# A change to a kernel

A Trainium2 kernel in Tile. Each change is traced through the code before it is run; then its result is given, and at the end why.

## The inputs

From the reference program:

~~~python
D_MODEL = 2048
BATCH = 1
SEQ = 256
DEPTH = 1
GRID_W = 64
PLE_DIM = 256
D_ATTN = D_MODEL // 2
D_CONV = D_MODEL - D_ATTN
N_HEADS = 8
HEAD_DIM = D_ATTN // N_HEADS
N_CONV_GROUPS = 8
CONV_W = 3
WIN_ROWS_MAX = 8
WIN_COLS = 16
D_FF = 5632
RMS_EPS = 1e-6
D_IN = 3 * D_ATTN + 3 * D_CONV
kernel_name = 'hybrid_natten_shortconv_macaron_block'
_first_inputs = setup_inputs
_narrow_inputs = setup_inputs
~~~

The reference program's inputs, by name, type and shape:

~~~text
x: float32 [1, 256, 2048]
p: float32 [1, 1, 256, 256]
ffn1_norm: float32 [1, 2048]
ffn1_wg: float32 [1, 2048, 5632]
ffn1_wu: float32 [1, 2048, 5632]
ffn1_wd: float32 [1, 5632, 2048]
mix_norm: float32 [1, 2048]
w_in: float32 [1, 2048, 6144]
rpb: float32 [1, 8, 15, 31]
conv_w: float32 [1, 3, 1024]
conv_b: float32 [1, 1024]
attn_out_norm: float32 [1, 1024]
conv_out_norm: float32 [1, 1024]
w_out: float32 [1, 2048, 2048]
ffn2_norm: float32 [1, 2048]
ffn2_wg: float32 [1, 2048, 5632]
ffn2_wu: float32 [1, 2048, 5632]
ffn2_wd: float32 [1, 5632, 2048]
ple_norm: float32 [1, 2048]
ple_w_gate: float32 [1, 2048, 2048]
ple_w_proj: float32 [1, 256, 2048]
final_norm: float32 [2048]
~~~

## The kernel

This version passes the check below. Parts that the changes do not touch are left out, as marked.

~~~python
from collections import deque
from contextlib import ExitStack
from functools import partial
import concourse.bass as bass
import concourse.tile as tile
from concourse import mybir
from concourse.masks import make_identity
from concourse._compat import with_exitstack
F32 = mybir.dt.float32
F32R = mybir.dt.float32r
BF16 = mybir.dt.bfloat16
AF = mybir.ActivationFunctionType
ALU = mybir.AluOpType
AX = mybir.AxisListType
PSUM = bass.MemoryType.PSUM
P = 128
D = 2048
DFF = 5632
KT = D // P
NC = D // 512
SEQ = 256
EPS = 1e-6
SCALE = 128.0 ** -0.5
NWARM = 9
COL = dict(ffn1=0, mix=16, ffn2=32, ple=48, attn=64, conv=72, cb=80, cw=88)
NCOL = 112
@with_exitstack
def block_kernel(ctx, tc, x, xT, pT, cols, fin, bias, mask,
                 wg1, ws1, wu1, wd1, win, wout, wg2, ws2, wu2, wd2, wpg, wpp, out):
    nc = tc.nc
    cpool = ctx.enter_context(tc.tile_pool(name="const", bufs=1))
    wpool = ctx.enter_context(tc.tile_pool(name="weights", bufs=1))
    work = ctx.enter_context(tc.tile_pool(name="work", bufs=2))
    small = ctx.enter_context(tc.tile_pool(name="small", bufs=4))
    psum = ctx.enter_context(tc.tile_pool(name="psum", bufs=2, space=PSUM))
    def act(out, in_, func=AF.Copy, **kw):
        nc.scalar.activation(out=out, in_=in_, func=func, **kw)
    stt = nc.vector.scalar_tensor_tensor
    tt = nc.vector.tensor_tensor
    def f(ap):
        return ap.bitcast(F32)
    col = cpool.tile([P, NCOL], F32, name="col")
    nc.sync.dma_start(out=col, in_=cols)
    ident = cpool.tile([P, P], F32, name="ident")
    make_identity(nc, ident)
    warm = cpool.tile([P, 1], F32, name="warm")
    nc.gpsimd.memset(warm, 1.0)
    act(warm, warm, AF.Silu)
    warm2 = work.tile([P, 512], BF16, tag="junk", name="warm2", bufs=1)
    nc.vector.memset(warm2, 0.0)
    wps = psum.tile([P, 512], F32, tag="tr", name="warm_ps")
    for i in range(NWARM):
        nc.tensor.matmul(wps, lhsT=warm2[:, 0:P], rhs=warm2, start=i == 0, stop=i == NWARM - 1)
    mhalf = cpool.tile([P, 8], F32, name="mhalf")
    nc.gpsimd.memset(mhalf, -0.5)
    h = [cpool.tile([P, D], F32, name=f"h{t}") for t in range(2)]
    aTh = [cpool.tile([P, 4, SEQ], F32R, name=f"aTh{c}") for c in range(4)]
    aTl = [cpool.tile([P, 4, SEQ], F32R, name=f"aTl{c}") for c in range(4)]
    banks = dict(wide=True, unit=0, tr=0)
    def tr_ps(name):
        banks["tr"] += 1
        tag = "pb" if banks["wide"] and banks["tr"] % 2 else "tr"
        return psum.tile([P, 512], F32, tag=tag, name=name)
    def unit_ps(name):
        banks["unit"] += 1
        tag = "pa" if banks["wide"] and banks["unit"] % 2 else "mm"
        return [psum.tile([P, 512], F32, tag=tag, name=f"{name}_{t}") for t in range(2)]
    def big(j, name):
        return (work.tile([P, 4, SEQ], F32R, tag=f"gh{j}", name=name + "h", bufs=1),
                work.tile([P, 4, SEQ], F32R, tag=f"gl{j}", name=name + "l", bufs=1))
    def wk(name):
        return work.tile([P, 512], F32, tag="wk", name=name, bufs=WK)
    WK = 10
    def raw_tile(name):
        return wpool.tile([P, 1024], F32, tag="raw", name=f"raw_{name}", bufs=8)
    def fetch(src, name):
        raw = raw_tile(name)
        nc.sync.dma_start(out=raw, in_=src)
        return raw
    def split(raw, name, parts=1):
        hi = wpool.tile([P, 1024], F32R, tag="whi", name=f"whi_{name}", bufs=5)
        lo = wpool.tile([P, 1024], F32R, tag="wlo", name=f"wlo_{name}", bufs=5)
        n = 1024 // parts
        for i in range(parts):
            sl = slice(i * n, (i + 1) * n)
            act(hi[:, sl], raw[:, sl])
            tt(out=lo[:, sl], in0=raw[:, sl], in1=f(hi[:, sl]), op=ALU.subtract)
        return hi, lo
    def mm3(ps, xh, xl, wh, wl, first, last):
        nc.tensor.matmul(ps, lhsT=xh, rhs=wh, start=first, stop=False)
        nc.tensor.matmul(ps, lhsT=xh, rhs=wl, start=False, stop=False)
        nc.tensor.matmul(ps, lhsT=xl, rhs=wh, start=False, stop=last)
    queue = deque()
    def pump(n=1):
        for _ in range(min(n, len(queue))):
            queue.popleft()()
    def pieces(w, n, name, lhs, flush_at=None, starting=False, hook=None, out=None):
        ps = unit_ps(name)
        if out is not None:
            out["pg"] = ps
        ng = 4 if flush_at is not None else len(lhs)
        for g in range(ng):
            if g == flush_at:
                pump(len(queue))
            if hook is not None:
                hook(g)
            xh, xl = lhs[g]
            for s in range(2):
                nm = f"{name}_{g}_{s}"
                src = w[n, g][:, s * 1024:(s + 1) * 1024]
                if starting:
                    raw = raw_tile(nm)
                    m = 1 if g == 0 else 2
                    for i in range(0, 2, m):
                        load_xT(g, 2 * s + i, m)
                        isl = slice(i * 512, (i + m) * 512)
                        nc.sync.dma_start(out=raw[:, isl], in_=src[:, isl])
                else:
                    raw = fetch(src, nm)
                hi, lo = split(raw, nm, 2 if starting else 1)
                for j in range(2):
                    k = s * 2 + j
                    kk = g * 4 + k
                    for t in range(2):
                        tsl = slice(t * P, (t + 1) * P)
                        mm3(ps[t], xh[:, k, tsl], xl[:, k, tsl],
                            hi[:, j * 512:(j + 1) * 512], lo[:, j * 512:(j + 1) * 512],
                            kk == 0, kk == ng * 4 - 1)
                pump()
                yield
        return ps
    def unit(*a, **kw):
        g = pieces(*a, **kw)
        while True:
            try:
                next(g)
            except StopIteration as e:
                return e.value
    aT = list(zip(aTh, aTl))
    def split_ps(ps, hi, lo):
        act(hi, ps)
        tt(out=lo, in0=ps, in1=f(hi), op=ALU.subtract)
    stats = {}
    nslot = {}
    def square_stat(which, i, t, o=None, n=512):
        if o is None:
            o = i * 512
        if (which, t) not in stats:
            stats[which, t] = small.tile([P, 5], F32, tag=f"ss{t}", name=f"ss_{which}_{t}", bufs=2)
            nslot[which, t] = 0
        nslot[which, t] += 1
        junk = work.tile([P, 512], F32, tag="junk", name=f"junk_{which}_{i}_{t}", bufs=1)
        act(junk[:, 0:n], h[t][:, o:o + n], AF.Square, accum_out=stats[which, t][:, i:i + 1])
    def rstd_of(which, only=None):
        nm = f"{which}_{only}"
        tsel = (0, 1) if only is None else (only,)
        n = len(tsel)
        s = small.tile([P, n], F32, tag="sm", name=f"sm_{nm}")
        for i, t in enumerate(tsel):
            nc.vector.tensor_reduce(out=s[:, i:i + 1], in_=stats[which, t][:, 0:nslot[which, t]],
                                    op=ALU.add, axis=AX.X)
        s2 = small.tile([P, n], F32, tag="sm2", name=f"sm2_{nm}")
        nc.vector.tensor_scalar(out=s2, in0=s, scalar1=1.0 / D, scalar2=EPS,
                                op0=ALU.mult, op1=ALU.add)
        r = small.tile([P, n], F32, tag="rstd", name=f"rstd_{nm}", bufs=4)
        nc.gpsimd.tensor_tensor(out=r, in0=s2, in1=mhalf[:, 0:n], op=ALU.pow)
        return r
    def next_aT(which, c, p):
        ps = tr_ps(f"trh_{which}_{c}_{p}")
        for kk in range(2):
            k = p * 2 + kk
            for t in range(2):
                nc.tensor.transpose(ps[:, kk * 256 + t * P:kk * 256 + (t + 1) * P],
                                    h[t][:, c * 512 + k * P:c * 512 + (k + 1) * P], ident)
        for kk in range(2):
            k = p * 2 + kk
            g = col[:, COL[which] + c * 4 + k:COL[which] + c * 4 + k + 1]
            act(aTh[c][:, k, :], ps[:, kk * 256:(kk + 1) * 256], scale=g)
            stt(out=aTl[c][:, k, :], in0=ps[:, kk * 256:(kk + 1) * 256], scalar=g,
                in1=f(aTh[c][:, k, :]), op0=ALU.mult, op1=ALU.subtract)
    def finish_chunk(which, c):
        for p in range(2):
            queue.append(partial(next_aT, which, c, p))
        if which == "ffn2" and c < 2:
            queue.append(partial(factors, which, c))
        for t in range(2):
            square_stat(which, c, t)
    xraw = {}
    def load_xT(c, k0, n):
        if c not in xraw:
            xraw[c] = work.tile([P, 4, SEQ], F32, tag="y", name=f"xT_{c}", bufs=2)
        raw = xraw[c]
        nc.sync.dma_start(out=raw[:, k0:k0 + n, :],
                          in_=xT[c].rearrange("p (k s) -> p k s", k=4)[:, k0:k0 + n, :])
        for k in range(k0, k0 + n):
            g = col[:, c * 4 + k:c * 4 + k + 1]
            act(aTh[c][:, k, :], raw[:, k, :], scale=g)
            stt(out=aTl[c][:, k, :], in0=raw[:, k, :], scalar=g, in1=f(aTh[c][:, k, :]),
                op0=ALU.mult, op1=ALU.subtract)
    def load_x(g):
        if g in (1, 2):
            t = g - 1
            nc.sync.dma_start(out=h[t], in_=x[t * P:(t + 1) * P, :])
            for c in range(4):
                square_stat("ffn1", c, t)
    def transpose_pair(z, p, name):
        ps = tr_ps(f"{name}_{p}")
        for kk in range(2):
            for t in range(2):
                nc.tensor.transpose(ps[:, kk * 256 + t * P:kk * 256 + (t + 1) * P],
                                    z[t][:, (p * 2 + kk) * P:(p * 2 + kk + 1) * P], ident)
        return ps.rearrange("p (k s) -> p k s", k=2)
    def pair_major(z, p, name, dst):
        hi, lo = dst
        tp = transpose_pair(z, p, name)
        split_ps(tp, hi[:, 2 * p:2 * p + 2, :], lo[:, 2 * p:2 * p + 2, :])
    SF = []
    homes = dict(ffn1=("v", "g2", "g3", "y"), ffn2=("v", "y", "g2", "g3"))
    pairs = dict(v=("vh", "vl"), y=("y", "y"), g2=("gh2", "gl2"), g3=("gh3", "gl3"))
    def factors(nm, c, raw=None):
        if c == 0:
            del SF[:]
        tags = pairs[homes[nm][c]]
        sh, sl = [work.tile([P, 4, 2, P], F32R, tag=tags[i], name=f"{nm}s{'hl'[i]}{c}",
                            bufs=2 if tags[i] == "y" else 1) for i in range(2)]
        SF.append((sh, sl))
        a = raw_tile(f"{nm}sa{c}")
        if raw is None:
            tt(out=a, in0=f(aTh[c].rearrange("p k s -> p (k s)")),
               in1=f(aTl[c].rearrange("p k s -> p (k s)")), op=ALU.add)
        else:
            for k in range(4):
                act(a[:, k * SEQ:(k + 1) * SEQ], raw[:, k, :],
                    scale=col[:, c * 4 + k:c * 4 + k + 1])
        a = a.rearrange("p (k e t s) -> p k e t s", k=2, e=2, t=2)
        v = raw_tile(f"{nm}sv{c}").rearrange("p (i k s) -> p i k s", i=4, k=2)
        tt(out=v[:, 0], in0=a[:, :, 0, 1], in1=a[:, :, 1, 1], op=ALU.subtract)
        tt(out=v[:, 2], in0=a[:, :, 0, 1], in1=a[:, :, 0, 0], op=ALU.subtract)
        tt(out=v[:, 1], in0=a[:, :, 1, 1], in1=v[:, 2], op=ALU.subtract)
        tt(out=v[:, 3], in0=a[:, :, 1, 0], in1=v[:, 1], op=ALU.subtract)
        act(sh, v)
        tt(out=sl, in0=v, in1=f(sh), op=ALU.subtract)
    def aux(i, k):
        c, j = k // 2, k % 2
        return SF[c][0][:, i - 1, j, :], SF[c][1][:, i - 1, j, :]
    def quad(r, o, k):
        c, j = k // 2, (k % 2) * 2 + o
        return aTh[c][:, j, r * P:(r + 1) * P], aTl[c][:, j, r * P:(r + 1) * P]
    class Pair:
        def __init__(self, nm, w, i, rstd):
            self.nm, self.w, self.i, self.rstd = f"{nm}s{i}", w, i, rstd
        def mm(self, q, x, w, k):
            xh, xl = x
            mm3(self.q[q], xh, xl, w[0], w[1], k == 0, k == 7)
        def step(self, n):
            if n < 8:
                if n == 0:
                    self.q = {q: psum.tile([P, 512], F32, tag=tag, name=f"{self.nm}q{q}")
                              for q, tag in ((7, "pa"), (2, "pa"), (6, "pb"), (4, "pb"))}
                r = [fetch(self.w[self.i, n, h_], f"{self.nm}_{n}_{h_}") for h_ in range(2)]
                b12, b21, b11, b22 = [r[h_][:, j * 512:(j + 1) * 512]
                                      for h_ in range(2) for j in range(2)]
                tt(out=b12, in0=b12, in1=b22, op=ALU.add)
                tt(out=b11, in0=b12, in1=b11, op=ALU.add)
                tt(out=b22, in0=b11, in1=b21, op=ALU.add)
                u = [split(r[h_], f"{self.nm}_{n}_{h_}") for h_ in range(2)]
                for q, x, h_, j in ((7, aux(3, n), 0, 0), (2, quad(0, 1, n), 0, 1),
                                    (6, aux(2, n), 1, 0), (4, quad(1, 1, n), 1, 1)):
                    self.mm(q, x, [z[:, j * 512:(j + 1) * 512] for z in u[h_]], n)
                return
            if n == 8:
                self.q = {q: psum.tile([P, 512], F32, tag=tag, name=f"{self.nm}q{q}")
                          for q, tag in ((1, "pa"), (5, "pa"), (3, "pb"))}
            k0 = 2 * (n - 8)
            rs = [fetch(self.w[self.i, k0, 1], f"{self.nm}_{n}_0")]
            t1 = raw_tile(f"{self.nm}_{n}_t")
            nc.sync.dma_start(out=t1.rearrange("p (k c) -> p k c", k=2),
                              in_=self.w[self.i, k0:k0 + 2, 0, :, 0:512].rearrange("k p c -> p k c"))
            rs.append(fetch(self.w[self.i, k0 + 1, 1], f"{self.nm}_{n}_1"))
            us = []
            for d in range(2):
                us.append(split(rs[d], f"{self.nm}_{n}_{d}"))
                sl = slice(d * 512, (d + 1) * 512)
                tt(out=t1[:, sl], in0=t1[:, sl], in1=rs[d][:, 0:512], op=ALU.add)
            us.append(split(t1, f"{self.nm}_{n}_t"))
            for d in range(2):
                u = [[z[:, j * 512:(j + 1) * 512] for z in us[d]] for j in range(2)]
                self.mm(1, quad(0, 0, k0 + d), u[0], k0 + d)
                self.mm(3, aux(4, k0 + d), u[1], k0 + d)
            for d in range(2):
                self.mm(5, aux(1, k0 + d), [z[:, d * 512:(d + 1) * 512] for z in us[2]], k0 + d)
        def half(self):
            q = self.q
            self.c = [wk(f"{self.nm}c{i}") for i in range(4)]
            c11, c12, c21, c22 = self.c
            act(c12, q[6])
            act(c11, q[2])
            tt(out=c22, in0=q[7], in1=c12, op=ALU.add)
            tt(out=c21, in0=q[4], in1=c22, op=ALU.subtract)
        def whole(self):
            q = self.q
            c11, c12, c21, c22 = self.c
            x = wk(f"{self.nm}x")
            act(x, q[1])
            tt(out=c11, in0=c11, in1=x, op=ALU.add)
            tt(out=c21, in0=c21, in1=x, op=ALU.add)
            tt(out=x, in0=q[5], in1=x, op=ALU.subtract)
            tt(out=c22, in0=c22, in1=x, op=ALU.add)
            tt(out=c12, in0=c12, in1=x, op=ALU.add)
            tt(out=c12, in0=q[3], in1=c12, op=ALU.add)
            for i, z in enumerate(self.c):
                act(z, z, AF.Silu, scale=self.rstd[:, i // 2:i // 2 + 1])
    def swiglu(nm, nxt, wg, ws, wu, wd, first):
        pend = []
        gate = {}
        def combine(u, pr, sched):
            banks["wide"] = pr is None
            if pr is None:
                while pend:
                    pend.pop()()
                for _ in u:
                    pass
                return
            for n, cnt in enumerate(sched):
                for i in range(cnt):
                    next(u, None)
                    while pend:
                        pend.pop()()
                pr.step(n)
                if n == 7:
                    pend.append(pr.half)
                if n == 11:
                    pend.append(pr.whole)
            for _ in u:
                assert False
        def up(fc, g, j):
            pu = yield from pieces(wu, fc, f"{nm}u{fc}", aT,
                                   hook=load_x if first and fc == 0 else None)
            if fc == 0:
                gate["rstd"] = rstd_of(nm)
                for t in range(2):
                    act(g[t], gate["pg"][t], AF.Silu, scale=gate["rstd"][:, t:t + 1])
            for t in range(2):
                stt(out=g[t], in0=pu[t], scalar=gate["rstd"][:, t:t + 1], in1=g[t],
                    op0=ALU.mult, op1=ALU.mult)
            dst = big(j, f"{nm}g{fc}")
            for p in range(2):
                queue.append(partial(pair_major, g, p, f"{nm}gT{fc}", dst))
            return dst
        def down(c0, gs, last):
            for c in range(4):
                po = yield from pieces(wd[:, c0:c0 + len(gs)], c, f"{nm}d{c0}_{c}", gs)
                for t in range(2):
                    hs = h[t][:, c * 512:(c + 1) * 512]
                    stt(out=hs, in0=po[t], scalar=0.5, in1=hs, op0=ALU.mult, op1=ALU.add)
                if last:
                    finish_chunk(nxt, c)
        def opening():
            if not first:
                gate["pg"] = yield from pieces(wg, 0, f"{nm}g0", aT)
            g = [wk(f"{nm}sg0_{t}") for t in range(2)]
            dst = yield from up(0, g, 0)
            yield
            pump(len(queue))
            yield
            yield from down(0, [dst], False)
        def period(i, pr):
            gs = []
            for j in range(2):
                gs.append((yield from up(1 + 2 * i + j, [pr.c[j], pr.c[2 + j]], j)))
            yield from down(1 + 2 * i, gs, i == 4)
        if first:
            banks["wide"] = True
            for n, _ in enumerate(pieces(wg, 0, f"{nm}g0", aT, starting=True, out=gate)):
                if n % 2:
                    factors(nm, n // 2, xraw[n // 2])
            sched = [2, 2, 1, 1, 1, 1, 1, 1, 2, 2, 2, 2]
        else:
            queue.append(partial(factors, nm, 2))
            queue.append(partial(factors, nm, 3))
            sched = [4, 3, 2, 3, 2, 2, 1, 1, 2, 2, 2, 2]
        pr = Pair(nm, ws, 0, None)
        combine(opening(), pr, sched)
        pr.rstd = gate["rstd"]
        for i in range(5):
            nx = Pair(nm, ws, i + 1, gate["rstd"]) if i < 4 else None
            combine(period(i, pr), nx, [2] * 8 + [4] * 4)
            pr = nx
        banks["wide"] = True
    swiglu("ffn1", "mix", wg1, ws1, wu1, wd1, True)
    rstd = rstd_of("mix")
    def evict_scaled(ps, name):
        z = []
        for t in range(2):
            zt = wk(f"{name}_{t}")
            act(zt, ps[t], scale=rstd[:, t:t + 1])
            z.append(zt)
        return z
    def group_norm(y, gcol, j, slot, name):
        yn = [None, None]
        def normalise(t):
            ps = tr_ps(f"yt_{name}_{t}")
            ss = small.tile([P, 4], F32, tag="gs", name=f"gs_{name}_{t}")
            for g in range(4):
                gsl = slice(g * P, (g + 1) * P)
                nc.tensor.transpose(ps[:, gsl], y[:, g, t * P:(t + 1) * P], ident)
            junk = work.tile([P, 512], F32, tag="junk", name=f"gj_{name}_{t}", bufs=1)
            for g in range(4):
                gsl = slice(g * P, (g + 1) * P)
                act(junk[:, gsl], ps[:, gsl], AF.Square, accum_out=ss[:, g:g + 1])
            s2 = small.tile([P, 4], F32, tag="gs2", name=f"gs2_{name}_{t}")
            nc.vector.tensor_scalar(out=s2, in0=ss, scalar1=1.0 / 128, scalar2=EPS,
                                    op0=ALU.mult, op1=ALU.add)
            r = small.tile([P, 4], F32, tag="gr", name=f"gr_{name}_{t}")
            nc.gpsimd.tensor_tensor(out=r, in0=s2, in1=mhalf[:, 0:4], op=ALU.pow)
            yn[t] = wk(f"yn_{name}_{t}")
            tt(out=yn[t].rearrange("p (g c) -> p g c", g=4),
               in0=ps.rearrange("p (g c) -> p g c", g=4),
               in1=r.unsqueeze(2).broadcast_to([P, 4, P]), op=ALU.mult)
        def gained(p):
            if p == 0:
                mixed[slot] = big(j, f"m_{name}")
            mh, ml = mixed[slot]
            tp = transpose_pair(yn, p, f"yn_{name}")
            for i in range(2):
                k = p * 2 + i
                g = col[:, gcol + k:gcol + k + 1]
                act(mh[:, k, :], tp[:, i, :], scale=g)
                stt(out=ml[:, k, :], in0=tp[:, i, :], scalar=g, in1=f(mh[:, k, :]),
                    op0=ALU.mult, op1=ALU.subtract)
        def both():
            normalise(0)
            normalise(1)
        return [both, lambda: None, partial(gained, 0), partial(gained, 1)]
    msk = cpool.tile([P, 64], F32, name="msk")
    nc.sync.dma_start(out=msk, in_=mask)
    mixed = [None] * 4
    def head_major(z, j, name, dst):
        def step(p):
            if p == 0:
                dst.append(big(j, name))
            pair_major(z, p, f"{name}T", dst[0])
        queue.append(partial(step, 0))
        queue.append(partial(step, 1))
    def attention(c):
# ... lines 446 to 451 left out
        y = work.tile([P, 4, SEQ], F32, tag="y", name=f"ya{c}", bufs=2)
        def scores(pr, t):
            nm = f"{c}_{pr}_{t}"
            (qh, ql), (kh, kl) = qd[0], kd[0]
            bm = work.tile([P, 512], F32, tag="bm", name=f"bm_{nm}", bufs=2)
# ... lines 457 to 469 left out
            mx = small.tile([P, 2], F32, tag="mx", name=f"mx_{nm}")
            nc.vector.tensor_reduce(out=mx, in_=s.rearrange("p (a b) -> p a b", a=2),
                                    op=ALU.max, axis=AX.X, negate=True)
            z = small.tile([P, 2], F32, tag="z", name=f"z_{nm}")
# ... lines 474 to 476 left out
            rz = small.tile([P, 2], F32, tag="rz", name=f"rz_{nm}")
# ... lines 478 to 482 left out
        def probT(hd):
            pr, i = hd // 2, hd % 2
            ps = tr_ps(f"pT_{c}_{hd}")
            for kt in range(2):
                for t in range(2):
                    nc.tensor.transpose(ps[:, kt * 256 + t * P:kt * 256 + (t + 1) * P],
                                        prob[pr, t][:, i * 256 + kt * P:i * 256 + (kt + 1) * P],
                                        ident)
            ph = work.tile([P, 512], F32R, tag="ph", name=f"ph_{c}_{hd}", bufs=2)
            pl = work.tile([P, 512], F32R, tag="pl", name=f"pl_{c}_{hd}", bufs=2)
            split_ps(ps, ph, pl)
            phl[hd] = ph, pl
# ... lines 495 to 507 left out
        queue.extend(partial(scores, pr, t) for pr in range(2) for t in range(2))
        pv = unit(win, 4 + c, f"v{c}", aT)
        vh = work.tile([P, 2, 512], F32R, tag="vh", name=f"vh{c}", bufs=1)
        vl = work.tile([P, 2, 512], F32R, tag="vl", name=f"vl{c}", bufs=1)
# ... lines 512 to 521 left out
    def conv(c):
        zc = evict_scaled(unit(win, 8 + c, f"c{c}", aT), f"c{c}")
        pu = unit(win, 10 + c, f"u{c}", aT)
# ... lines 525 to 527 left out
        y = work.tile([P, 4, SEQ], F32, tag="y", name=f"yc{c}", bufs=2)
        def w(j, g):
            o = COL["cw"] + j * 8 + c * 4 + g
            return col[:, o:o + 1]
        def taps(p):
            tp = transpose_pair(zc, p, f"cu{c}")
            for i in range(2):
                g = p * 2 + i
                act(y[:, g, :], tp[:, i, :], AF.Identity, scale=w(1, g),
                    bias=col[:, COL["cb"] + c * 4 + g:COL["cb"] + c * 4 + g + 1])
                stt(out=y[:, g, 1:], in0=tp[:, i, 0:SEQ - 1], scalar=w(0, g), in1=y[:, g, 1:],
                    op0=ALU.mult, op1=ALU.add)
                stt(out=y[:, g, 0:SEQ - 1], in0=tp[:, i, 1:], scalar=w(2, g),
                    in1=y[:, g, 0:SEQ - 1], op0=ALU.mult, op1=ALU.add)
        def gate(p):
            tp = transpose_pair(zb, p, f"zb{c}")
            tt(out=y[:, 2 * p:2 * p + 2, :], in0=tp, in1=y[:, 2 * p:2 * p + 2, :], op=ALU.mult)
        queue.extend(partial(taps, p) for p in range(2))
# ... lines 546 to 553 left out
        po = unit(wout, c, f"o{c}", mixed, flush_at=3 if c == 0 else 4)
# ... lines 555 to 559 left out
    rstd = rstd_of("ple")
    praw = wk("praw").rearrange("p (k s) -> p k s", k=2)
    nc.sync.dma_start(out=praw, in_=pT.rearrange("p (k s) -> p k s", k=2))
    pTh = work.tile([P, 512], F32R, tag="ph", name="pTh", bufs=2).rearrange("p (k s) -> p k s", k=2)
    pTl = work.tile([P, 512], F32R, tag="pl", name="pTl", bufs=2).rearrange("p (k s) -> p k s", k=2)
    act(pTh, praw)
    tt(out=pTl, in0=praw, in1=f(pTh), op=ALU.subtract)
    gfin = [work.tile([P, 1024], F32, tag=f"gl{i}", name=f"gfin{i}", bufs=1) for i in range(2)]
    for i in range(2):
        nc.sync.dma_start(out=gfin[i], in_=fin[i].broadcast_to([P, 1024]))
    hgt = [work.tile([P, 1024], F32, tag=f"gh{i}", name=f"hg{i}", bufs=1) for i in range(4)]
    hg = [[hgt[t * 2 + c // 2][:, (c % 2) * 512:(c % 2 + 1) * 512] for c in range(4)]
          for t in range(2)]
    def ple_sig(t, i, n, pgate):
        s = wk(f"sig{i}_{t}")[:, 0:n]
        act(s, pgate, AF.Sigmoid, scale=rstd[:, t:t + 1])
        return s
    def ple_add(t, i, o, n, s, proj):
        tt(out=s, in0=s, in1=proj, op=ALU.mult)
        hs = h[t][:, o:o + n]
        tt(out=hs, in0=hs, in1=s, op=ALU.add)
        square_stat("fin", i, t, o, n)
    for c in range(4):
        hi, lo = split(fetch(wpp[c // 2][:, (c % 2) * 1024:(c % 2 + 1) * 1024], f"ppr{c}"), f"pp{c}")
# ... lines 584 to 589 left out
        pr = []
# ... lines 591 to 601 left out
    pg = unit_ps("pg3")
    pgb = tr_ps("pg3_b")
    late = []
    for g in range(4):
        xh, xl = aT[g]
# ... lines 607 to 626 left out
    for a, b, c_, d, kk in late:
        mm3(pg[0], a[:, 0:P], b[:, 0:P], c_, d, False, kk == 15)
    for o, dst in ((0, pg[1]), (256, pgb)):
        for a, b, c_, d, kk in late:
            mm3(dst[:, 0:256], a[:, P:], b[:, P:], c_[:, o:o + 256], d[:, o:o + 256],
                False, kk == 15)
    def finish(t):
        r = rstd_of("fin", t)
        for c in range(3):
            if c == 1:
                nc.vector.tensor_scalar_mul(hg[t][c], hg[t][c], r)
            else:
                act(hg[t][c], hg[t][c], scale=r)
            nc.sync.dma_start(out=out[t * P:(t + 1) * P, c * 512:(c + 1) * 512], in_=hg[t][c])
        stt(out=hg[t][3], in0=h[t][:, 1536:], scalar=r, in1=gfin[1][:, 512:],
            op0=ALU.mult, op1=ALU.mult)
        nc.sync.dma_start(out=out[t * P:(t + 1) * P, 1536:], in_=hg[t][3])
    ple_add(0, 3, 1536, 512, ple_sig(0, 3, 512, pg[0]), pr[0])
    sa = ple_sig(1, 3, 256, pg[1][:, 0:256])
# ... lines 646 to 650 left out
def kernel(x, p, ffn1_norm, ffn1_wg, ffn1_wu, ffn1_wd, mix_norm, w_in, rpb, conv_w, conv_b,
# ... lines 652 to 656 left out
    def tiles(w):
        w = np.asarray(w)[0]
        k, n = w.shape
        return np.ascontiguousarray(
            w.reshape(k // 512, 4, P, n // 512, 512).transpose(3, 0, 2, 1, 4)
        ).reshape(n // 512, k // 512, P, 2048)
    def quads(w):
        w = np.asarray(w)[0][:, 512:]
        return np.ascontiguousarray(
            w.reshape(8, 2, P, 5, 2, 512)[:, (0, 1, 0, 1), :, :, (1, 0, 0, 1)]
            .reshape(2, 2, 8, P, 5, 512).transpose(4, 2, 0, 3, 1, 5)).reshape(5, 8, 2, P, 1024)
    def kmajor(a):
        a = np.asarray(a)
        c = a.shape[1] // 512
        return np.ascontiguousarray(
            a.T.reshape(c, 4, P, SEQ).transpose(0, 2, 1, 3)).reshape(c, P, 4 * SEQ)
    def colv(v):
        return np.asarray(v).reshape(-1, P).T
# ... lines 675 to 688 left out
    st = np.clip(c64 - 8, 0, 48)
# ... lines 690 to 709 left out
    args = [nc.dram_tensor(f"in_{n}", a.shape, mybir.dt.from_np(a.dtype),
                           kind="ExternalInput").ap() for n, a in arrays.items()]
    args.append(nc.dram_tensor("out_0", (SEQ, D), F32, kind="ExternalOutput").ap())
# ... lines 713 to 717 left out
~~~

## The check

Each version is built for the chip and then run in the instruction-level simulator with its race detector on. The run must end, and the outputs must be finite and agree with the reference within bounds. A version can fail by a data race, a semaphore race, a deadlock, NaN or inf, wrong values, a read of memory that it has not written, or a refusal by the build. The simulator fills memory that was never written with NaN and refuses most reads of bytes that still belong to an earlier tile. Tile gives a tile its slot at its first write; tiles of one tag take their slots in the order in which the code first writes them, while other ready work may be reordered; a deadlock over slots is found when the kernel is built. The race detector takes semaphore waits and drains, with what follows from them, as order. Queue order serves between TensorE's matmuls and transposes, except in the row-tile case below; on another engine it does not order a compute instruction's write after an earlier compute instruction's read, whatever the distance. It also counts as data races, when nothing orders them, two engines on one PSUM bank and 32-partition quadrant, reads included; two matmuls from different row tiles of one tiling mode into one bank and quadrant; and two Pool instructions in which different Q7 cores both read or both write the same 16 partitions, the cores being counted from each operand's start partition. A wait on an engine's compute instruction covers its earlier compute instructions. Most reads of SBUF or PSUM bytes last written under another tensor's name are refused, padding included.

## Change 1, to the kernel above

~~~diff
--- before.py
+++ after.py
@@ -61,9 +61,9 @@
         banks["tr"] += 1
         tag = "pb" if banks["wide"] and banks["tr"] % 2 else "tr"
         return psum.tile([P, 512], F32, tag=tag, name=name)
-    def unit_ps(name):
+    def unit_ps(name, wide=True):
         banks["unit"] += 1
-        tag = "pa" if banks["wide"] and banks["unit"] % 2 else "mm"
+        tag = "pa" if wide and banks["unit"] % 2 else "mm"
         return [psum.tile([P, 512], F32, tag=tag, name=f"{name}_{t}") for t in range(2)]
     def big(j, name):
         return (work.tile([P, 4, SEQ], F32R, tag=f"gh{j}", name=name + "h", bufs=1),
@@ -71,15 +71,16 @@
     def wk(name):
         return work.tile([P, 512], F32, tag="wk", name=name, bufs=WK)
     WK = 10
+    HELD = 6
     def raw_tile(name):
-        return wpool.tile([P, 1024], F32, tag="raw", name=f"raw_{name}", bufs=8)
+        return wpool.tile([P, 1024], F32, tag="raw", name=f"raw_{name}", bufs=6)
     def fetch(src, name):
         raw = raw_tile(name)
         nc.sync.dma_start(out=raw, in_=src)
         return raw
     def split(raw, name, parts=1):
-        hi = wpool.tile([P, 1024], F32R, tag="whi", name=f"whi_{name}", bufs=5)
-        lo = wpool.tile([P, 1024], F32R, tag="wlo", name=f"wlo_{name}", bufs=5)
+        hi = wpool.tile([P, 1024], F32R, tag="whi", name=f"whi_{name}", bufs=HELD)
+        lo = wpool.tile([P, 1024], F32R, tag="wlo", name=f"wlo_{name}", bufs=HELD)
         n = 1024 // parts
         for i in range(parts):
             sl = slice(i * n, (i + 1) * n)
@@ -94,48 +95,74 @@
     def pump(n=1):
         for _ in range(min(n, len(queue))):
             queue.popleft()()
-    def pieces(w, n, name, lhs, flush_at=None, starting=False, hook=None, out=None):
+    def products(ps, x, k, w, kk, last):
+        for j in range(2):
+            for t in range(2):
+                tsl = slice(t * P, (t + 1) * P)
+                mm3(ps[t], x[0][:, k + j, tsl], x[1][:, k + j, tsl],
+                    w[0][:, j * 512:(j + 1) * 512], w[1][:, j * 512:(j + 1) * 512],
+                    kk + j == 0, kk + j == last)
+    def unit(w, n, name, lhs, flush_at=None):
         ps = unit_ps(name)
-        if out is not None:
-            out["pg"] = ps
-        ng = 4 if flush_at is not None else len(lhs)
+        ng = len(lhs)
         for g in range(ng):
             if g == flush_at:
                 pump(len(queue))
-            if hook is not None:
-                hook(g)
-            xh, xl = lhs[g]
             for s in range(2):
                 nm = f"{name}_{g}_{s}"
-                src = w[n, g][:, s * 1024:(s + 1) * 1024]
-                if starting:
-                    raw = raw_tile(nm)
-                    m = 1 if g == 0 else 2
-                    for i in range(0, 2, m):
-                        load_xT(g, 2 * s + i, m)
-                        isl = slice(i * 512, (i + m) * 512)
-                        nc.sync.dma_start(out=raw[:, isl], in_=src[:, isl])
-                else:
-                    raw = fetch(src, nm)
-                hi, lo = split(raw, nm, 2 if starting else 1)
-                for j in range(2):
-                    k = s * 2 + j
-                    kk = g * 4 + k
-                    for t in range(2):
-                        tsl = slice(t * P, (t + 1) * P)
-                        mm3(ps[t], xh[:, k, tsl], xl[:, k, tsl],
-                            hi[:, j * 512:(j + 1) * 512], lo[:, j * 512:(j + 1) * 512],
-                            kk == 0, kk == ng * 4 - 1)
+                wt = split(fetch(w[n, g][:, s * 1024:(s + 1) * 1024], nm), nm)
+                products(ps, lhs[g], 2 * s, wt, g * 4 + 2 * s, ng * 4 - 1)
                 pump()
-                yield
         return ps
-    def unit(*a, **kw):
-        g = pieces(*a, **kw)
-        while True:
-            try:
-                next(g)
-            except StopIteration as e:
-                return e.value
+    def unit_items(w, n, name, lhs, done, wide=False, early=None, late=None):
+        st = {}
+        ng = len(lhs)
+        def prep(g, s):
+            nm = f"{name}_{g}_{s}"
+            src = w[n, g][:, s * 1024:(s + 1) * 1024]
+            if early is not None:
+                out = early(g, s, nm, src)
+            else:
+                out = split(fetch(src, nm), nm)
+            if late is not None:
+                late(g, s)
+            return out
+        def run(g, s, wt):
+            if "ps" not in st:
+                banks["wide"] = wide
+                st["ps"] = unit_ps(name, wide)
+            products(st["ps"], lhs[g], 2 * s, wt, g * 4 + 2 * s, ng * 4 - 1)
+            if g == ng - 1 and s == 1:
+                done(st["ps"])
+            pump()
+        for g in range(ng):
+            for s in range(2):
+                yield 1, partial(prep, g, s), partial(run, g, s)
+    def drive(items):
+        bb = nc.cur_bb.bb
+        first = len(bb.instructions)
+        held = 0
+        todo = deque()
+        def run_one():
+            cost, data, run = todo.popleft()
+            run(data)
+            return cost
+        for cost, prep, run in items:
+            while held + cost > HELD:
+                held -= run_one()
+            todo.append((cost, prep() if prep is not None else None, run))
+            held += cost
+        while todo:
+            run_one()
+        prev = {}
+        for ins in list(bb.instructions)[first:]:
+            e = ins.engine
+            if str(e).endswith('SP'): continue
+            if e in prev:
+                tc.add_manual_dep(ins, prev[e], mybir.DependencyInfo(
+                    mybir.DependencyClass.NoSync, mybir.DependencyReason.DATA),
+                    reason="program order")
+            prev[e] = ins.name
     aT = list(zip(aTh, aTl))
     def split_ps(ps, hi, lo):
         act(hi, ps)
@@ -182,7 +209,8 @@
         for p in range(2):
             queue.append(partial(next_aT, which, c, p))
         if which == "ffn2" and c < 2:
-            queue.append(partial(factors, which, c))
+            for p in range(2):
+                queue.append(partial(factors, which, c, p))
         for t in range(2):
             square_stat(which, c, t)
     xraw = {}
@@ -217,29 +245,31 @@
     SF = []
     homes = dict(ffn1=("v", "g2", "g3", "y"), ffn2=("v", "y", "g2", "g3"))
     pairs = dict(v=("vh", "vl"), y=("y", "y"), g2=("gh2", "gl2"), g3=("gh3", "gl3"))
-    def factors(nm, c, raw=None):
-        if c == 0:
+    def factors(nm, c, p, raw=None):
+        if c == 0 and p == 0:
             del SF[:]
-        tags = pairs[homes[nm][c]]
-        sh, sl = [work.tile([P, 4, 2, P], F32R, tag=tags[i], name=f"{nm}s{'hl'[i]}{c}",
-                            bufs=2 if tags[i] == "y" else 1) for i in range(2)]
-        SF.append((sh, sl))
-        a = raw_tile(f"{nm}sa{c}")
+        if p == 0:
+            tags = pairs[homes[nm][c]]
+            SF.append([work.tile([P, 4, 2, P], F32R, tag=tags[i], name=f"{nm}s{'hl'[i]}{c}",
+                                 bufs=2 if tags[i] == "y" else 1) for i in range(2)])
+        sh, sl = SF[c]
+        a = wk(f"{nm}sa{c}_{p}")
+        k = 2 * p
         if raw is None:
-            tt(out=a, in0=f(aTh[c].rearrange("p k s -> p (k s)")),
-               in1=f(aTl[c].rearrange("p k s -> p (k s)")), op=ALU.add)
+            tt(out=a, in0=f(aTh[c][:, k:k + 2, :].rearrange("p k s -> p (k s)")),
+               in1=f(aTl[c][:, k:k + 2, :].rearrange("p k s -> p (k s)")), op=ALU.add)
         else:
-            for k in range(4):
-                act(a[:, k * SEQ:(k + 1) * SEQ], raw[:, k, :],
-                    scale=col[:, c * 4 + k:c * 4 + k + 1])
-        a = a.rearrange("p (k e t s) -> p k e t s", k=2, e=2, t=2)
-        v = raw_tile(f"{nm}sv{c}").rearrange("p (i k s) -> p i k s", i=4, k=2)
-        tt(out=v[:, 0], in0=a[:, :, 0, 1], in1=a[:, :, 1, 1], op=ALU.subtract)
-        tt(out=v[:, 2], in0=a[:, :, 0, 1], in1=a[:, :, 0, 0], op=ALU.subtract)
-        tt(out=v[:, 1], in0=a[:, :, 1, 1], in1=v[:, 2], op=ALU.subtract)
-        tt(out=v[:, 3], in0=a[:, :, 1, 0], in1=v[:, 1], op=ALU.subtract)
-        act(sh, v)
-        tt(out=sl, in0=v, in1=f(sh), op=ALU.subtract)
+            for i in range(2):
+                act(a[:, i * SEQ:(i + 1) * SEQ], raw[:, k + i, :],
+                    scale=col[:, c * 4 + k + i:c * 4 + k + i + 1])
+        a11, a21, a12, a22 = [a[:, i * P:(i + 1) * P] for i in range(4)]
+        v = wk(f"{nm}sv{c}_{p}").rearrange("p (i s) -> p i s", i=4)
+        tt(out=v[:, 0], in0=a21, in1=a22, op=ALU.subtract)
+        tt(out=v[:, 2], in0=a21, in1=a11, op=ALU.subtract)
+        tt(out=v[:, 1], in0=a22, in1=v[:, 2], op=ALU.subtract)
+        tt(out=v[:, 3], in0=a12, in1=v[:, 1], op=ALU.subtract)
+        act(sh[:, :, p], v)
+        tt(out=sl[:, :, p], in0=v, in1=f(sh[:, :, p]), op=ALU.subtract)
     def aux(i, k):
         c, j = k // 2, k % 2
         return SF[c][0][:, i - 1, j, :], SF[c][1][:, i - 1, j, :]
@@ -247,48 +277,57 @@
         c, j = k // 2, (k % 2) * 2 + o
         return aTh[c][:, j, r * P:(r + 1) * P], aTl[c][:, j, r * P:(r + 1) * P]
     class Pair:
-        def __init__(self, nm, w, i, rstd):
-            self.nm, self.w, self.i, self.rstd = f"{nm}s{i}", w, i, rstd
+        def __init__(self, nm, w, i, gate):
+            self.nm, self.w, self.i, self.gate = f"{nm}s{i}", w, i, gate
         def mm(self, q, x, w, k):
             xh, xl = x
             mm3(self.q[q], xh, xl, w[0], w[1], k == 0, k == 7)
-        def step(self, n):
+        def prep(self, n):
+            nm = f"{self.nm}_{n}"
+            w = self.w[self.i]
             if n < 8:
-                if n == 0:
-                    self.q = {q: psum.tile([P, 512], F32, tag=tag, name=f"{self.nm}q{q}")
-                              for q, tag in ((7, "pa"), (2, "pa"), (6, "pb"), (4, "pb"))}
-                r = [fetch(self.w[self.i, n, h_], f"{self.nm}_{n}_{h_}") for h_ in range(2)]
+                r = [fetch(w[n, h_], f"{nm}_{h_}") for h_ in range(2)]
                 b12, b21, b11, b22 = [r[h_][:, j * 512:(j + 1) * 512]
                                       for h_ in range(2) for j in range(2)]
                 tt(out=b12, in0=b12, in1=b22, op=ALU.add)
                 tt(out=b11, in0=b12, in1=b11, op=ALU.add)
                 tt(out=b22, in0=b11, in1=b21, op=ALU.add)
-                u = [split(r[h_], f"{self.nm}_{n}_{h_}") for h_ in range(2)]
+                return [split(r[h_], f"{nm}_{h_}") for h_ in range(2)]
+            k0 = 2 * (n - 8)
+            rs = [fetch(w[k0, 1], f"{nm}_0"), fetch(w[k0 + 1, 1], f"{nm}_1")]
+            t1 = raw_tile(f"{nm}_t")
+            nc.sync.dma_start(out=t1.rearrange("p (k c) -> p k c", k=2),
+                              in_=w[k0:k0 + 2, 0, :, 0:512].rearrange("k p c -> p k c"))
+            us = [split(rs[d], f"{nm}_{d}") for d in range(2)]
+            for d in range(2):
+                sl = slice(d * 512, (d + 1) * 512)
+                tt(out=t1[:, sl], in0=t1[:, sl], in1=rs[d][:, 0:512], op=ALU.add)
+            return us + [split(t1, f"{nm}_t")]
+        def run(self, n, us):
+            if n in (0, 8):
+                self.q = {q: psum.tile([P, 512], F32, tag=tag, name=f"{self.nm}q{q}")
+                          for q, tag in (((7, "pa"), (2, "pa"), (6, "pb"), (4, "pb")) if n == 0
+                                         else ((1, "pa"), (5, "pa"), (3, "pb")))}
+            def col_of(u, j):
+                return [z[:, j * 512:(j + 1) * 512] for z in u]
+            if n < 8:
                 for q, x, h_, j in ((7, aux(3, n), 0, 0), (2, quad(0, 1, n), 0, 1),
                                     (6, aux(2, n), 1, 0), (4, quad(1, 1, n), 1, 1)):
-                    self.mm(q, x, [z[:, j * 512:(j + 1) * 512] for z in u[h_]], n)
+                    self.mm(q, x, col_of(us[h_], j), n)
+                if n == 7:
+                    self.half()
                 return
-            if n == 8:
-                self.q = {q: psum.tile([P, 512], F32, tag=tag, name=f"{self.nm}q{q}")
-                          for q, tag in ((1, "pa"), (5, "pa"), (3, "pb"))}
             k0 = 2 * (n - 8)
-            rs = [fetch(self.w[self.i, k0, 1], f"{self.nm}_{n}_0")]
-            t1 = raw_tile(f"{self.nm}_{n}_t")
-            nc.sync.dma_start(out=t1.rearrange("p (k c) -> p k c", k=2),
-                              in_=self.w[self.i, k0:k0 + 2, 0, :, 0:512].rearrange("k p c -> p k c"))
-            rs.append(fetch(self.w[self.i, k0 + 1, 1], f"{self.nm}_{n}_1"))
-            us = []
             for d in range(2):
-                us.append(split(rs[d], f"{self.nm}_{n}_{d}"))
-                sl = slice(d * 512, (d + 1) * 512)
-                tt(out=t1[:, sl], in0=t1[:, sl], in1=rs[d][:, 0:512], op=ALU.add)
-            us.append(split(t1, f"{self.nm}_{n}_t"))
+                self.mm(1, quad(0, 0, k0 + d), col_of(us[d], 0), k0 + d)
+                self.mm(3, aux(4, k0 + d), col_of(us[d], 1), k0 + d)
             for d in range(2):
-                u = [[z[:, j * 512:(j + 1) * 512] for z in us[d]] for j in range(2)]
-                self.mm(1, quad(0, 0, k0 + d), u[0], k0 + d)
-                self.mm(3, aux(4, k0 + d), u[1], k0 + d)
-            for d in range(2):
-                self.mm(5, aux(1, k0 + d), [z[:, d * 512:(d + 1) * 512] for z in us[2]], k0 + d)
+                self.mm(5, aux(1, k0 + d), col_of(us[2], d), k0 + d)
+            if n == 11:
+                self.whole()
+        def items(self):
+            for n in range(12):
+                yield 2 if n < 8 else 3, partial(self.prep, n), partial(self.run, n)
         def half(self):
             q = self.q
             self.c = [wk(f"{self.nm}c{i}") for i in range(4)]
@@ -308,84 +347,109 @@
             tt(out=c22, in0=c22, in1=x, op=ALU.add)
             tt(out=c12, in0=c12, in1=x, op=ALU.add)
             tt(out=c12, in0=q[3], in1=c12, op=ALU.add)
-            for i, z in enumerate(self.c):
-                act(z, z, AF.Silu, scale=self.rstd[:, i // 2:i // 2 + 1])
+            def silu(t):
+                for z in self.c[2 * t:2 * t + 2]:
+                    act(z, z, AF.Silu, scale=self.gate["rstd"][:, t:t + 1])
+            for t in range(2):
+                queue.append(partial(silu, t))
     def swiglu(nm, nxt, wg, ws, wu, wd, first):
-        pend = []
         gate = {}
-        def combine(u, pr, sched):
-            banks["wide"] = pr is None
-            if pr is None:
-                while pend:
-                    pend.pop()()
-                for _ in u:
-                    pass
-                return
-            for n, cnt in enumerate(sched):
-                for i in range(cnt):
-                    next(u, None)
-                    while pend:
-                        pend.pop()()
-                pr.step(n)
-                if n == 7:
-                    pend.append(pr.half)
-                if n == 11:
-                    pend.append(pr.whole)
-            for _ in u:
-                assert False
-        def up(fc, g, j):
-            pu = yield from pieces(wu, fc, f"{nm}u{fc}", aT,
-                                   hook=load_x if first and fc == 0 else None)
-            if fc == 0:
-                gate["rstd"] = rstd_of(nm)
+        g0 = [wk(f"{nm}sg0_{t}") for t in range(2)]
+        def merge(u, pr, sched):
+            s_items = pr.items()
+            for cnt in sched:
+                for _ in range(cnt):
+                    yield next(u)
+                yield next(s_items)
+            assert next(u, None) is None
+        def gate0(early=None, late=None):
+            def done(ps):
+                gate["pg"] = ps
+                if not first:
+                    silu0()
+            return unit_items(wg, 0, f"{nm}g0", aT, done, wide=first, early=early, late=late)
+        def silu0():
+            gate["rstd"] = rstd_of(nm)
+            for t in range(2):
+                act(g0[t], gate["pg"][t], AF.Silu, scale=gate["rstd"][:, t:t + 1])
+        def up(fc, g, dst, wide=False, late=None):
+            def done(pu):
+                if first and fc == 0:
+                    silu0()
+                gs = g()
                 for t in range(2):
-                    act(g[t], gate["pg"][t], AF.Silu, scale=gate["rstd"][:, t:t + 1])
-            for t in range(2):
-                stt(out=g[t], in0=pu[t], scalar=gate["rstd"][:, t:t + 1], in1=g[t],
-                    op0=ALU.mult, op1=ALU.mult)
-            dst = big(j, f"{nm}g{fc}")
-            for p in range(2):
-                queue.append(partial(pair_major, g, p, f"{nm}gT{fc}", dst))
-            return dst
-        def down(c0, gs, last):
+                    stt(out=gs[t], in0=pu[t], scalar=gate["rstd"][:, t:t + 1], in1=gs[t],
+                        op0=ALU.mult, op1=ALU.mult)
+                dst.append(big(fc - 1 & 1, f"{nm}g{fc}"))
+                for p in range(2):
+                    queue.append(partial(pair_major, gs, p, f"{nm}gT{fc}", dst[-1]))
+            return unit_items(wu, fc, f"{nm}u{fc}", aT, done, wide=wide, late=late)
+        class Lazy:
+            def __init__(self, sets, n):
+                self.sets, self.n = sets, n
+            def __len__(self):
+                return self.n
+            def __getitem__(self, i):
+                return self.sets[i]
+        def down(c0, n, sets, last, wide=False):
             for c in range(4):
-                po = yield from pieces(wd[:, c0:c0 + len(gs)], c, f"{nm}d{c0}_{c}", gs)
-                for t in range(2):
-                    hs = h[t][:, c * 512:(c + 1) * 512]
-                    stt(out=hs, in0=po[t], scalar=0.5, in1=hs, op0=ALU.mult, op1=ALU.add)
-                if last:
-                    finish_chunk(nxt, c)
+                def done(po, c=c):
+                    for t in range(2):
+                        hs = h[t][:, c * 512:(c + 1) * 512]
+                        stt(out=hs, in0=po[t], scalar=0.5, in1=hs, op0=ALU.mult, op1=ALU.add)
+                    if last:
+                        finish_chunk(nxt, c)
+                yield from unit_items(wd[:, c0:c0 + n], c, f"{nm}d{c0}_{c}", Lazy(sets, n), done,
+                                      wide=wide)
+        def nothing(fn=None):
+            return 0, None, lambda _: fn() if fn is not None else None
         def opening():
-            if not first:
-                gate["pg"] = yield from pieces(wg, 0, f"{nm}g0", aT)
-            g = [wk(f"{nm}sg0_{t}") for t in range(2)]
-            dst = yield from up(0, g, 0)
-            yield
-            pump(len(queue))
-            yield
-            yield from down(0, [dst], False)
-        def period(i, pr):
-            gs = []
+            sets = []
+            if first:
+                def late(g, s):
+                    load_x(g) if s == 0 else None
+                    if g == 0:
+                        factors(nm, 3, s, xraw[3])
+                yield from up(0, lambda: g0, sets, late=late)
+            else:
+                yield from gate0()
+                yield from up(0, lambda: g0, sets)
+            yield nothing()
+            yield nothing(lambda: pump(len(queue)))
+            yield from down(0, 1, sets, False)
+        def period(i, pr, wide=False):
+            sets = []
             for j in range(2):
-                gs.append((yield from up(1 + 2 * i + j, [pr.c[j], pr.c[2 + j]], j)))
-            yield from down(1 + 2 * i, gs, i == 4)
-        if first:
-            banks["wide"] = True
-            for n, _ in enumerate(pieces(wg, 0, f"{nm}g0", aT, starting=True, out=gate)):
-                if n % 2:
-                    factors(nm, n // 2, xraw[n // 2])
-            sched = [2, 2, 1, 1, 1, 1, 1, 1, 2, 2, 2, 2]
-        else:
-            queue.append(partial(factors, nm, 2))
-            queue.append(partial(factors, nm, 3))
-            sched = [4, 3, 2, 3, 2, 2, 1, 1, 2, 2, 2, 2]
-        pr = Pair(nm, ws, 0, None)
-        combine(opening(), pr, sched)
-        pr.rstd = gate["rstd"]
-        for i in range(5):
-            nx = Pair(nm, ws, i + 1, gate["rstd"]) if i < 4 else None
-            combine(period(i, pr), nx, [2] * 8 + [4] * 4)
-            pr = nx
+                yield from up(1 + 2 * i + j, lambda j=j: [pr.c[j], pr.c[2 + j]], sets, wide)
+            yield from down(1 + 2 * i, 2, sets, i == 4, wide)
+        def early(g, s, nm_, src):
+            raw = raw_tile(nm_)
+            m = 1 if g == 0 else 2
+            for i in range(0, 2, m):
+                load_xT(g, 2 * s + i, m)
+                isl = slice(i * 512, (i + m) * 512)
+                nc.sync.dma_start(out=raw[:, isl], in_=src[:, isl])
+            out = split(raw, nm_, 2)
+            if g > 0:
+                factors(nm, g - 1, s, xraw[g - 1])
+            return out
+        def everything():
+            if first:
+                yield from gate0(early)
+                sched = [2, 2, 1, 1, 1, 1, 1, 1, 2, 2, 2, 2]
+            else:
+                for c in (2, 3):
+                    for p in range(2):
+                        queue.append(partial(factors, nm, c, p))
+                sched = [4, 3, 2, 3, 2, 2, 1, 1, 2, 2, 2, 2]
+            pr = Pair(nm, ws, 0, gate)
+            yield from merge(opening(), pr, sched)
+            for i in range(4):
+                nx = Pair(nm, ws, i + 1, gate)
+                yield from merge(period(i, pr), nx, [2] * 8 + [4] * 4)
+                pr = nx
+            yield from period(4, pr, True)
+        drive(everything())
         banks["wide"] = True
     swiglu("ffn1", "mix", wg1, ws1, wu1, wd1, True)
     rstd = rstd_of("mix")
~~~

### Trace

1. The hunks, in order.
- `unit_ps(name, wide=True)`: the choice between PSUM tags `pa` and `mm` follows an argument instead of `banks["wide"]`.
- `HELD = 6`: tag `raw` goes from 8 to 6 slots, `whi` and `wlo` from 5 to 6.
- `pieces` is replaced by `products`, a plain `unit`, `unit_items` (prep and run halves) and `drive`. `drive` runs preps ahead and chains each engine except SP with manual edges.
- `factors` works in halves, with `wk` scratch instead of `raw`; `finish_chunk` queues both halves.
- `Pair` gets `prep`, `run` and `items`; its SiLU goes through `queue`.
- `swiglu` is rewritten: `merge`, `gate0`, `silu0`, `up`, `Lazy`, `down`, `opening`, `period`, `early`, `everything`. `big(fc - 1 & 1, ...)` changes the home of chunk 0.

2. Item counts against the schedules. The ffn1 opening yields 8 (up) + 2 (nothing) + 8 (down, 4 columns × 1 group × 2) = 18, and `[2, 2, 1, 1, 1, 1, 1, 1, 2, 2, 2, 2]` sums to 18. The ffn2 opening yields 26 and its list sums to 26. A period yields 16 + 16 = 32 and `[2] * 8 + [4] * 4` is 32. `assert next(u, None) is None` holds.

3. Can the look-ahead exceed the `whi` slots? `while held + cost > HELD: held -= run_one()` runs old items before the next prep. Costs are 0, 1, 2 or 3, equal to the splits each prep makes, so at most 6 are held. A prep needs at most 3 raws of 6. In program order those tags fit.

4. Is the SiLU emitted before its readers? `whole` queues two calls at Pair item 11. The next period's up has 8 items; its first two pumps run them, and `done` reads `pr.c` at the eighth. `c[2 * t:2 * t + 2]` with `rstd[:, t]` matches the old `i // 2`. The second gate set of a period has `pair_major` p=0 pumped in the last up item and p=1 in the first down item, while down reads that set only from g=1. Order holds.

5. Precedence: `fc - 1 & 1` is `(fc - 1) & 1`. fc=0 gives 1, fc=1 gives 0, fc=2 gives 1. Tags gh1/gl1 serve fc=0 and are read by down(0) before fc=2 rewrites them. No clash with homes g2 and g3.

6. Tag `y` (2 slots) in ffn1: xT_2 must wait for xT_0, whose last reader is `factors(nm, 0, 1, ...)` in the g=1 preps, which is earlier. For c=3 the home is `y` twice. `factors(nm, 3, 0)` writes sh into xT_2's slot, then sl needs xT_3's slot. But xT_3's k=2,3 are last read in `factors(nm, 3, 1)`, in the next prep. Is that a cycle? The late reads are `act(a[...], raw[...])` on ScalarE. Between sh and those reads, ScalarE has only the next split's `act(hi)`, whose slot is freed by gate matmuls already emitted. The blocked write is on VectorE, and those ScalarE instructions need nothing from VectorE after it. It resolves, tightly; it would have been a cycle had `a` been formed on VectorE.

7. PSUM tags, first ffn1 trips. Each tag has two banks: tr, pb, mm, pa. The first unit is the gate: `unit_items(wg, 0, ..., wide=first, ...)`, so `unit_ps(name, True)` raises `banks["unit"]` from 0 to 1. That is odd, so both gate accumulators get tag `pa`. When are they released? With `first` true, `done` only stores `gate["pg"] = ps`; the read is `act(g0[t], gate["pg"][t], AF.Silu, ...)` in `silu0`, called from the `done` of up fc=0, that is inside the run of its eighth item.

8. What takes `pa` meanwhile? Up fc=0 has `wide=False`, so it takes `mm`. `merge` with schedule 2, 2, 1, ... yields u0, u1, then Pair item 0, then u2, u3, Pair 1, u4, Pair 2, u5, Pair 3, u6, Pair 4, u7. `todo` is first in, first out, so runs are emitted in that order. Pair run 0 makes q7 and q2 with tag `pa`, and its first matmul writes q7. Both `pa` banks still belong to the gate accumulators, so that matmul must wait for `silu0`.

9. Could the TensorE put u2 to u7 ahead of Pair 0? In the earlier kernel no manual edge tied the two streams, and the scheduler was free to let up matmuls pass the blocked Pair ones. Now `drive` walks the traced instructions and calls `tc.add_manual_dep(ins, prev[e], ...)` for every engine but SP, reason "program order". Each matmul is therefore held behind the previous matmul in the code. Edge direction: the later instruction is the first argument and the earlier one's name the second, the same sense in which a NoSync edge runs from later traced instructions to the one they follow.

10. The cycle follows. Pair 0's matmul into q7 needs a `pa` slot. The slot needs the gate tiles released, so it needs the Silu reads in `silu0`. In program order those reads follow the matmuls of u7; `silu0` is emitted after them. The matmuls of u2 to u7 are chained behind Pair 0's matmul on TensorE.
Independently, ScalarE is chained too: the Silu sits behind `act(hi)` of items prepared after Pair 0, whose `whi` slots need Pair 0's matmuls finished.

11. Does earlier slack break it? Only two `pa` slots exist, and both gate tiles are live. `banks["wide"]` does not enter `unit_ps` any more, and no unit precedes the gate to change the parity: the warm-up uses tag `tr` directly. The earlier kernel's tolerance of the same tag choice rested on reordering, with Pair's second weight half going to `pb` and freeing its slots. How exactly its `whi` slots sufficed the Trainium skill does not say, but in the new version no slot count helps, because the TensorE chain alone closes the loop.

12. ffn2 briefly: the gate is `wide=False`, `done` calls `silu0` at once, and Pair 0 starts after four items with `pa` free of the gate. The cycle is specific to ffn1.

13. Weighing. Steps 2 to 6 close. Steps 7 to 10 give a slot cycle on `pa` in the first feed-forward, on every schedule, since the manual chain forbids the only order that would free the banks. A slot deadlock is found while the kernel is built, before any value or race can matter. The forecast is a deadlock.

Verdict before the run: it deadlocks (chance of passing: 8 in 100).

### Result

The version deadlocked.

~~~text
DeadlockException: Deadlock detected!
Tile bm_0_1_0_6458 (needed by I-6459, InstDMACopy from kernel.py::521) is waiting for a slot of tag 'bm' of pool 'work' (bufs=2); all of that tag's slots are held by bm_0_0_0_6380, bm_0_0_1_6419.
Tile ffn1s0q7_494 (needed by I-498, InstMatmult from kernel.py::91) is waiting for a slot of tag 'pa' of pool 'psum' (bufs=2); all of that tag's slots are held by ffn1g0_0_235, ffn1g0_1_236.
Tile whi_ffn1u0_2_0_512 (needed by I-514, InstActivation from kernel.py::37) is waiting for a slot of tag 'whi' of pool 'weights' (bufs=6); all of that tag's slots are held by whi_ffn1s0_0_0_399, whi_ffn1s0_0_1_403, whi_ffn1s0_1_0_486, whi_ffn1s0_1_1_490, whi_ffn1u0_1_0_421, whi_ffn1u0_1_1_449.
Tile raw_ffn1u0_3_0_610 (needed by I-611, InstDMACopy from kernel.py::79) is waiting for a slot of tag 'raw' of pool 'weights' (bufs=6); all of that tag's slots are held by raw_ffn1s0_2_0_538, raw_ffn1s0_2_1_540, raw_ffn1s0_3_0_583, raw_ffn1s0_3_1_585, raw_ffn1u0_2_0_510, raw_ffn1u0_2_1_565.
If the tiles on a line above must be live at the same time, raise bufs= for their tag or give some of them another tag.
  line 777, in kernel: with tile.TileContext(nc) as tc:
~~~

## Trying a fix

Steps 7 to 10 found this: `ffn1s0q7_494` waits for `pa`, held by `ffn1g0_0_235` and `ffn1g0_1_236` until `silu0`, chained behind that matmul. The gate's own `done` must empty both banks; SBUF tiles `g0` can carry its sums until `rstd` exists.

~~~diff
--- before.py
+++ after.py
@@ -366,5 +366,9 @@
             def done(ps):
                 gate["pg"] = ps
-                if not first:
+                if first:
+                    for t in range(2):
+                        act(g0[t], ps[t])
+                    gate["pg"] = g0
+                else:
                     silu0()
             return unit_items(wg, 0, f"{nm}g0", aT, done, wide=first, early=early, late=late)
~~~

The two copies stand after the gate's last matmul and before Pair 0's first, so both `pa` slots come free in program order. `silu0` then works in place on fp32 data. `g0` takes two of ten `wk` slots earlier; with factor scratch or four Pair results and `x` it still fits. The message's `raw` and `bm` waits look like consequences. The main risk is a fault hidden so far, in the manual edges or the tight `y` handover. Chance of passing: 70 in 100.

The patched version passed the check.

The pass confirms that emptying the gate's banks in its own `done` breaks the cycle, and that `g0` fits in `wk`; the patched version was not run on a chip. It cures the fault and keeps every edge of `drive`, at the price of two ScalarE copies. "chained behind that matmul" is true not directly but through slots such as those of `whi`: `drive` links instructions of one engine, and `silu0` holds no matmul. Relaxing those edges is another place to mend.

## Why change 1 failed

The rule is that a slot comes free only when the last use of its tile is done. By data, the Silu reads in `silu0` need the gate matmuls, `g0` and `rstd`, and nothing from the up matmuls. What holds them back is `tc.add_manual_dep(...)` in `drive`, which fixes program order within each engine except SP.

On TensorE, the matmuls of the up g=1 items are chained behind Pair 0's blocked one, so their two `whi` tiles stay held beside four of the Pair's. ScalarE then stops at the split of the next up item, and the Silu is chained behind that split. The cycle closes through ScalarE and `whi`. The `raw` line follows from the stalled splits, and the `bm` line is likely a later load held up behind them.

The rule comes from the code's edges and the slot holders in the message. The earlier kernel also put the gate in `pa`; the absence of these edges protected it.

On a chip. The build stops while the instructions are being ordered, so no program exists and nothing reaches a chip.

The trace in hindsight. Step 10's second half decided it: the Silu sits behind `act(hi)` on ScalarE, whose `whi` slots wait for Pair 0; I-514 and I-498 confirm it.

Step 10's first loop does not close by itself. The Silu is emitted after the matmuls of u7 but depends on no up matmul. So step 11's "the TensorE chain alone closes the loop" is false, and "no slot count helps" does not follow from it: a chain that holds back the Silu is needed too, and ScalarE stops for want of `whi` slots.

Step 11 also credits the earlier kernel to "freeing its slots" through `pb`. Without the edges, the Silu itself was free to move early.

The trace saw in step 7 that `done` only stores `gate["pg"] = ps`. The patched version changes just that, keeps the edges and passes.

To carry over. When a change adds program-order edges to engines, follow the last use of the tile in each slot along its own engine's chain, and the instructions that make its inputs along theirs. Check that nothing ahead of them there waits, through any tag, for that same slot.
